# A change to a kernel

A Trainium2 kernel in Tile. Each change is traced through the code before it is run; then its result is given, and at the end why.

## The inputs

From the reference program:

~~~python
D_MODEL = 2048
BATCH = 1
SEQ = 512
DEPTH = 1
CTX_LEN = 256
GRID_W = 64
MIX_WIDTH = D_MODEL
MLSTM_HEAD_DIM = 128
MLSTM_HEADS = (MIX_WIDTH // 2) // MLSTM_HEAD_DIM
MLSTM_WIDTH = MLSTM_HEADS * MLSTM_HEAD_DIM
MLSTM_CHUNK = 128
DIFF_V_DIM = 128
DIFF_QK_DIM = DIFF_V_DIM // 2
DIFF_HEADS = (MIX_WIDTH - MLSTM_WIDTH) // DIFF_V_DIM
DIFF_WIDTH = DIFF_HEADS * DIFF_V_DIM
ROPE_FREQS = DIFF_QK_DIM // 4
ROPE_BASE = 10000.0
Q_BLOCK = 128
D_FF = 5632
CONV_W = 3
N_MOD = 6
EPS = 1e-6
OFF_MQ = 0
OFF_MK = MLSTM_WIDTH
OFF_MV = 2 * MLSTM_WIDTH
OFF_MO = 3 * MLSTM_WIDTH
OFF_MG = 4 * MLSTM_WIDTH
OFF_DQ = OFF_MG + 4 * MLSTM_HEADS
OFF_DK = OFF_DQ + DIFF_HEADS * 2 * DIFF_QK_DIM
OFF_DV = OFF_DK + DIFF_HEADS * 2 * DIFF_QK_DIM
IN_COLS = OFF_DV + DIFF_WIDTH
kernel_name = "hybrid_mlstm_diffattn_convffn_dit_block"
~~~

The reference program's inputs, by name, type and shape:

~~~text
x: float32 [1, 512, 2048]
c: float32 [1, 2048]
ctx: float32 [1, 256, 2048]
c_ctx: float32 [2048]
w_mod: float32 [1, 2048, 12288]
b_mod: float32 [1, 12288]
g_pre_mix: float32 [1, 2048]
g_post_mix: float32 [1, 2048]
w_in: float32 [1, 2048, 7200]
b_gate: float32 [1, 4, 8]
conv_qk_w: float32 [1, 3, 2048]
conv_qk_b: float32 [1, 2048]
g_mlstm: float32 [1, 1024]
lambda_q1: float32 [1, 64]
lambda_k1: float32 [1, 64]
lambda_q2: float32 [1, 64]
lambda_k2: float32 [1, 64]
g_diff: float32 [1, 128]
w_out: float32 [1, 2048, 2048]
g_pre_ffn: float32 [1, 2048]
g_post_ffn: float32 [1, 2048]
w_up: float32 [1, 2048, 11264]
conv_ffn_w: float32 [1, 3, 11264]
conv_ffn_b: float32 [1, 11264]
w_down: float32 [1, 5632, 2048]
~~~

## The kernel

This version passes the check below. Parts that the changes do not touch are left out, as marked.

~~~python
from contextlib import ExitStack
import concourse.bass as bass
import concourse.tile as tile
from concourse import mybir
F32 = mybir.dt.float32
F32R = mybir.dt.float32r
AF = mybir.ActivationFunctionType
ALU = mybir.AluOpType
AX = mybir.AxisListType
PSUM = bass.MemoryType.PSUM
DRAM = bass.MemoryType.DRAM
P = 128
D = 2048
KT = 16
TL = 512
TC = 256
TA = TL + TC
NH = 8
# ... lines 19 to 22 left out
QS = 64 ** -0.5
KS = 128 ** -0.5
MQ, MK, MV, MO, DQ, DK, DV = 0, 8, 16, 24, 32, 40, 48
MG = 56
# ... lines 27 to 29 left out
MIXG = [[0, 1, 2, 3], [8, 9, 10, 11], [4, 5, 12, 13], [6, 7, 14, 15]]
# ... lines 31 to 36 left out
    return out, off
COLS, NCOLS = _cols([
    ("c2", 32), ("bA", 32), ("gpm", 16),
    ("bg", 1), ("cqk", 64), ("gml", 8), ("gdf", 1), ("cff", 88 * 4), ("lam", 256),
])
# ... lines 42 to 50 stand in the diff
        his, los = [], []
        if act:
            bh, bl = self.act("wact"), self.act("wact")
        for j in range(n // 512):
            if j % 2 == 0:
                w = min(1024, n - j * 512)
                raw = self.p_raw.tile([P, 1024], F32, tag="raw", name="raw")
                self.nc.sync.dma_start(raw[:, :w], src[:, j * 512:j * 512 + w])
            if act:
                hi, lo = bh[:, j, :], bl[:, j, :]
            else:
                hi = self.p_w.tile([P, 512], F32R, tag="whi", name="whi")
                lo = self.p_w.tile([P, 512], F32R, tag="wlo", name="wlo")
# ... lines 64 to 68 left out
            return his[p][:, q:q + w], los[p][:, q:q + w]
        return get
    def act(self, name):
        return self.p_act.tile([P, 4, 512], F32R, tag="act", name=name)
    def split(self, hi, lo, src):
# ... lines 74 to 80 stand in the diff
    def setup(self, ctx):
        nc, tc, I = self.nc, self.tc, self.I
        e = ctx.enter_context
        self.p_c = e(tc.tile_pool(name="const", bufs=1))
        self.p_slot = e(tc.tile_pool(name="slots", bufs=30))
        self.p_act = e(tc.tile_pool(name="acts", bufs=8))
        self.p_raw = e(tc.tile_pool(name="raw", bufs=3))
        self.p_w = e(tc.tile_pool(name="w", bufs=4))
        self.p_s = e(tc.tile_pool(name="small", bufs=2))
        self.ps_mm = e(tc.tile_pool(name="ps_mm", bufs=2, space=PSUM))
        self.ps_cx = e(tc.tile_pool(name="ps_cx", bufs=1, space=PSUM))
        self.ps_big = e(tc.tile_pool(name="ps_big", bufs=1, space=PSUM))
        self.ps_sm = e(tc.tile_pool(name="ps_sm", bufs=3, space=PSUM))
        self.dram = e(tc.tile_pool(name="scr", bufs=1, space=DRAM))
# ... lines 95 to 98 left out
        self.ident = self.T("ident")
        self.ones = self.T("ones")
        self.mhalf = self.p_c.tile([P, 8], F32, name="mhalf")
        nc.vector.memset(self.mhalf, -0.5)
    def C(self, n):
        a, b = COLS[n]
        return self.cols[:, a:b]
    def T(self, n):
        a, b = TABS[n]
        return self.tabs[:, a:b]
# ... lines 109 to 112 left out
    def rms_bcast(self, xs, w, name):
        nc = self.nc
        def tmp(n):
            return self.p_st.tile([P, 512], F32, tag=n, name=name + n, bufs=2 if n in ("rsq", "rrb") else 1)
        acc = tmp("racc")
        for k in range(KT):
            if k == 0:
                nc.scalar.activation(acc[:, :w], xs[0], AF.Square)
            else:
                sq = tmp("rsq")
                nc.scalar.activation(sq[:, :w], xs[k], AF.Square)
                nc.vector.tensor_tensor(acc[:, :w], acc[:, :w], sq[:, :w], ALU.add)
# ... lines 125 to 157 stand in the diff
                                self.C("gpm")[:, kt:kt + 1], ALU.add, ALU.mult)
    def modulate_in(self, kt, which, x, rb, w, hi, lo):
        nc = self.nc
        s = self.modc[:, kt, 2 + which:3 + which]
        sh = self.modc[:, kt, which:which + 1]
        nc.vector.tensor_tensor(x, x, rb[:, :w], ALU.mult)
        nc.scalar.activation(hi, x, AF.Identity, bias=sh, scale=s)
        nc.vector.tensor_scalar(x, x, s, sh, ALU.mult, ALU.add)
        nc.vector.tensor_tensor(lo, x, hi.bitcast(F32), ALU.subtract)
    def modb_steps(self):
        nc, I = self.nc, self.I
        for q in range(4):
            for cc in range(4):
                acc = self.slot("macc")
                for kg in range(4):
                    for j in range(4):
                        if j % 2 == 0:
                            raw = self.p_raw.tile([P, 1024], F32, tag="raw", name="raw")
                            nc.sync.dma_start(raw, I["wmB"][q, cc, kg, :, j * 512:(j + 2) * 512])
                        kc = kg * 4 + j
                        c = self.c1[:, kc:kc + 1]
                        r = raw[:, j % 2 * 512:(j % 2 + 1) * 512]
                        if kc == 0:
                            nc.vector.tensor_scalar(acc, r, c, None, ALU.mult)
                        else:
# ... lines 183 to 200 stand in the diff
        self.modc = pc.tile([P, KT, 4], F32, name="modc_sb")
        self.bA1 = pc.tile([P, KT], F32, name="bA1")
        self.c1 = pc.tile([P, KT], F32, name="c1")
# ... lines 204 to 210 stand in the diff
        nc.scalar.activation(l2, l2, AF.Exp)
        nc.vector.tensor_tensor(self.nlam, l2[:, 1:2], l2[:, 0:1], ALU.subtract)
        nc.vector.tensor_scalar(self.nlam, self.nlam, -LAM_INIT, None, ALU.add)
        self.steps = self.modb_steps()
        self.nstep = 0
        self.mix = [None] * KT
        self.mix_d = self.dram.tile([KT, P, TL], F32, name="mix_d")
# ... lines 218 to 253 stand in the diff
            next(self.steps, None)
    def lat_tile(self, m):
        ps, _ = self.proj(m, False)
        self.acc[m] = self.slot("acc")
        self.nc.scalar.copy(self.acc[m], ps)
    def spill(self, ms):
        for m in ms:
            self.nc.gpsimd.dma_start(self.acc_d[m], self.acc.pop(m))
    def startup(self):
        nc, I = self.nc, self.I
        self.csil = self.p_st.tile([P, KT, 32], F32, name="csil", bufs=1)
        c2 = self.C("c2").rearrange("p (k j) -> p k j", j=2)
        th = self.p_st.tile([P, KT, 2], F32, name="cth", bufs=1)
        nc.scalar.activation(th, c2, AF.Tanh, scale=0.5)
# ... lines 268 to 277 left out
        rb = self.rms_bcast(xs, TL, "rx")
        self.ah = [self.act("lhi") for _ in range(4)]
        self.al = [self.act("llo") for _ in range(4)]
        def prep(kt):
            self.mod_a(kt)
            hi, lo = self.hl(kt)
            self.modulate_in(kt, 0, xs[kt], rb, TL, hi, lo)
        for kt in range(KB):
# ... lines 286 to 291 stand in the diff
                    for kt in range((kb + 1) * KB + half * KB // 2, (kb + 1) * KB + (half + 1) * KB // 2):
                        prep(kt)
                for j in range(6):
                    m = FIRST[half * 6 + j]
                    n += 1
                    if n % 5 < 2:
                        ps = self.ps_mm.tile([P, 512], F32, tag="mm", name="mm0")
                    else:
                        ps = self.ps_sm.tile([P, 512], F32, tag="sm", name="mm0")
                    for k2 in range(KB):
                        self.mm3(ps, *get((j * KB + k2) * P, P), *self.hl(kb * KB + k2), k2 == 0, k2 == KB - 1)
                    if kb == 0:
                        self.acc[m] = self.slot("acc")
# ... lines 305 to 322 stand in the diff
    def proj(self, m, with_ctx):
        get = self.load_w(self.I["w1"][m], 2048)
        psl = self.ps_mm.tile([P, 512], F32, tag="mm", name="mm")
        psc = None
        if with_ctx:
            psc = self.ps_cx.tile([P, 512], F32, tag="cx", name="cx")[:, :TC]
# ... lines 329 to 338 stand in the diff
        nc = self.nc
        pa = self.p_at1
        self.cos = self.slot("cos")
        self.sin = self.slot("sin")
# ... lines 343 to 345 left out
        c = self.C("cqk").rearrange("p (a b) -> p a b", b=4)
        nc.vector.tensor_scalar(self.cw[:, 0:8, :], c[:, 0:8, :], 0.5, None, ALU.mult)
        nc.vector.tensor_scalar(self.cw[:, 8:16, :], c[:, 8:16, :], 0.5 * KS, None, ALU.mult)
        self.gml = pa.tile([P, 8], F32, name="gml")
# ... lines 350 to 367 stand in the diff
                nc.vector.tensor_copy(dst[0:8, 0:TC], gc[r:r + 8, :])
                nc.vector.tensor_copy(dst[0:8, TC:TA], gl[r:r + 8, :])
                nc.vector.tensor_copy(dst[32:40, 0:TL], gl[r + 32:r + 40, :])
                nc.vector.tensor_copy(dst[32:40, TL:TA], gc[r + 32:r + 40, :])
# ... lines 372 to 402 left out
            W_ = F_
# ... lines 404 to 406 left out
            nc.vector.tensor_tensor(v3(S_), v3(I_), bc(ml), ALU.subtract)
            nc.vector.tensor_scalar(S_[0:8, 0:P], S_[0:8, 0:P], dl[0:8, 1:2], None, ALU.add)
            nc.vector.tensor_scalar(S_[32:40, TA - P:TA], S_[32:40, TA - P:TA], dl[32:40, 4:5], None, ALU.add)
            nc.scalar.activation(S_, S_, AF.Exp)
# ... lines 411 to 416 stand in the diff
            self.flcol = pa.tile([P, 6, 2, 8], F32, name="flcol")
# ... lines 418 to 461 stand in the diff
        w = self.cw[:, 8 + h, :]
        self.conv3(k[:, 0:TC], psc, w, TC)
# ... lines 464 to 542 stand in the diff
            po = self.ps_sm.tile([P, 512], F32, tag="sm", name="o")
            js = slice(j * P, (j + 1) * P)
# ... lines 545 to 557 stand in the diff
            nc.vector.reciprocal(den, den)
# ... lines 559 to 572 stand in the diff
        nc.vector.stream_shuffle(t, src, [i ^ 16 for i in range(32)])
# ... lines 574 to 634 stand in the diff
        else:
            self.mix[k] = t
    def junk(self):
        return self.p_s.tile([P, P], F32, tag="junk", name="junk", bufs=1)
    def get_mix(self, k):
        if self.mix[k] is None:
            self.mix[k] = self.slot("mixr")
            self.nc.sync.dma_start(self.mix[k], self.mix_d[k])
        return self.mix[k]
    def nat_unit(self, get, acts, tt, y, cc, first, pool, tag):
        nc = self.nc
        ts = slice(tt * P, (tt + 1) * P)
# ... lines 647 to 652 stand in the diff
        else:
            nc.vector.tensor_tensor(y[tt][cc], ps, y[tt][cc], ALU.add)
    def nat_group(self, wsrc, acts, y, first, pool, tag):
        for cc in range(4):
            get = self.load_w(wsrc(cc), 2048)
            for tt in range(4):
                self.nat_unit(get, acts, tt, y, cc, first, pool, tag)
    def nat_last(self, wsrc, acts, y, pool, tag, n_act, each, post):
        gets = [self.load_w(wsrc(cc), 2048, act=cc < n_act) for cc in range(4)]
        for tt in range(4):
            for cc in range(4):
                self.nat_unit(gets[cc], acts, tt, y, cc, False, pool, tag)
# ... lines 665 to 671 stand in the diff
    def stat(self, ss, cc, t):
        self.nc.scalar.activation(self.junk5(), t, AF.Square, accum_out=ss[:, cc:cc + 1])
    def junk5(self):
        return self.p_x.tile([P, 512], F32, tag="junk5", name="junk5", bufs=2)
    def stat_done(self, ss):
        r = self.p_s.tile([P, 1], F32, tag="rs1", name="rs1")
        self.nc.vector.reduce_sum(r, ss, axis=AX.X)
        self.rstd(r, r, 1, 1.0 / D)
        return r
    def load_row(self, g):
        out = []
        for cc in range(4):
            t = self.p_x.tile([P, 512], F32, tag="row", name="row", bufs=12)
            self.nc.sync.dma_start(t, self.gg_d[g:g + 1, cc * 512:(cc + 1) * 512].broadcast_to([P, 512]))
            out.append(t)
# ... lines 687 to 695 stand in the diff
        def each(tt, cc):
            self.stat(ssy[tt], cc, y[tt][cc])
            nc.vector.tensor_tensor(y[tt][cc], y[tt][cc], rows[0][cc], ALU.mult)
        def post(tt):
# ... lines 700 to 702 left out
            for cc in range(4):
                xn = self.slot("xn")
                cs = slice(cc * 512, (cc + 1) * 512)
                nc.sync.dma_start(xn, I["xn"][tt, :, cs])
                nc.vector.scalar_tensor_tensor(xn, y[tt][cc], r, xn, ALU.mult, ALU.add)
                self.stat(ss, cc, xn)
                nc.gpsimd.dma_start(self.x1_d[tt, :, cs], xn)
                xs.append(xn)
            r2 = self.stat_done(ss)
# ... lines 712 to 728 stand in the diff
            ts = slice(tt * P, (tt + 1) * P)
# ... lines 730 to 736 stand in the diff
        get = self.load_w(self.I["wu"][m], 2048)
        ps = self.ps_mm.tile([P, 512], F32, tag="mm", name="mm")
        for kt in range(KT):
            self.mm3(ps, *get(kt * P, P), *self.hl(kt), kt == 0, kt == KT - 1)
# ... lines 741 to 747 stand in the diff
        self.y = y = [[None] * 4 for _ in range(4)]
        rows = []
        ssy = [self.new_ss() for _ in range(4)]
        def each(tt, cc):
            self.stat(ssy[tt], cc, y[tt][cc])
            nc.vector.tensor_tensor(y[tt][cc], y[tt][cc], rows[cc], ALU.mult)
        def post(tt):
            r = self.stat_done(ssy[tt])
            for cc in range(4):
                x1 = self.slot("x1")
                cs = slice(cc * 512, (cc + 1) * 512)
# ... lines 759 to 787 left out
def kernel(**inputs):
# ... lines 789 to 792 left out
    A = {k: np.asarray(v) for k, v in inputs.items()}
# ... lines 794 to 815 left out
    wo = A["w_out"][0].reshape(KT, P, 4, 512)[np.array(MIXG)]
# ... lines 817 to 830 left out
    bg = np.zeros((P,), f32)
# ... lines 832 to 838 left out
    cf = np.concatenate([A["conv_ffn_w"][0], A["conv_ffn_b"][0][None]], axis=0)
# ... lines 840 to 859 left out
    rope = np.stack([np.tile(np.cos(ang).T, (2, 1)), np.tile((np.sin(ang) * sgn).T, (2, 1))])
    arrays["rope"] = con(rope.astype(f32))
    nc = bacc.Bacc("TRN2", target_bir_lowering=False, num_devices=1)
    I = {}
# ... lines 864 to 871 left out
~~~

## The check

Each version is built for the chip and then run in the instruction-level simulator with its race detector on. The run must end, and the outputs must be finite and agree with the reference within bounds. A version can fail by a data race, a semaphore race, a deadlock, NaN or inf, wrong values, a read of memory that it has not written, or a refusal by the build. The simulator fills memory that was never written with NaN and refuses most reads of bytes that still belong to an earlier tile. Tile gives a tile its slot at its first write; tiles of one tag take their slots in the order in which the code first writes them, while other ready work may be reordered; a deadlock over slots is found when the kernel is built.

## Change 1, to the kernel above

~~~diff
--- before.py
+++ after.py
@@ -42,9 +42,37 @@
 TABS, NTABS = _cols([
     ("ident", 128), ("mf", 128), ("mb", 128), ("ones", 128), ("sel", 2),
 ])
+class Head:
+    pass
 class Prog:
     def __init__(self, tc, I, out):
         self.tc, self.nc, self.I, self.out = tc, tc.nc, I, out
+        self.pin = False
+        self.ntick = 0
+        self.later = []
+        self.queues = ([], [])
+    def mm(self, *a, **k):
+        return self.pe(self.nc.tensor.matmul(*a, **k))
+    def tr(self, out, in_, ident):
+        return self.pe(self.nc.tensor.transpose(out, in_, ident))
+    def pe(self, ins):
+        if self.pin:
+            self.tc.keep_in_program_order(ins)
+        return ins
+    def tick(self):
+        if not self.pin:
+            return
+        self.ntick += 1
+        while self.later and self.later[0][0] <= self.ntick:
+            self.later.pop(0)[1]()
+        q = self.queues[self.ntick % 2]
+        if q and next(q[0], True):
+            q.pop(0)
+    def defer(self, n, fn):
+        if self.pin:
+            self.later.append((self.ntick + n, fn))
+        else:
+            fn()
     def slot(self, name, dt=F32):
         return self.p_slot.tile([P, 512], dt, tag="slot", name=name)
     def load_w(self, src, n, act=False):
@@ -74,7 +102,7 @@
         self.nc.scalar.copy(hi, src)
         self.nc.vector.tensor_tensor(lo, src, hi.bitcast(F32), ALU.subtract)
     def mm3(self, ps, whi, wlo, ahi, alo, start, stop):
-        mm = self.nc.tensor.matmul
+        mm = self.mm
         mm(ps, whi, ahi, start=start, stop=False)
         mm(ps, whi, alo, start=False, stop=False)
         mm(ps, wlo, ahi, start=False, stop=stop)
@@ -125,33 +153,33 @@
         n = w // P
         pss = self.ps_sm.tile([P, 512], F32, tag="sm", name=name + "_ss")
         for j in range(n):
-            nc.tensor.matmul(pss[:, j:j + 1], acc[:, j * P:(j + 1) * P], self.ones[:, 0:1], start=True, stop=True)
+            self.mm(pss[:, j:j + 1], acc[:, j * P:(j + 1) * P], self.ones[:, 0:1], start=True, stop=True)
         r = self.p_s.tile([P, 4], F32, tag="r4", name=name + "_r")
         self.rstd(r[:, :n], pss[:, :n], n, 1.0 / D)
         dg = tmp("rdg")
         for j in range(n):
             nc.vector.tensor_scalar(dg[:, j * P:(j + 1) * P], self.ident, r[:, j:j + 1], None, ALU.mult)
         psb = self.ps_sm.tile([P, 512], F32, tag="sm", name=name + "_b")
-        nc.tensor.matmul(psb[:, :w], self.ones, dg[:, :w], start=True, stop=True)
+        self.mm(psb[:, :w], self.ones, dg[:, :w], start=True, stop=True)
         rb = tmp("rrb")
         nc.scalar.copy(rb[:, :w], psb[:, :w])
         return rb
     def mod_a(self, kt):
         nc, I = self.nc, self.I
         ps = self.ps_big.tile([P, 1024], F32, tag="big", name="mod")
-        for half in range(2):
-            raw = self.p_mr.tile([P, 2048], F32, tag="mraw", name="mraw")
-            nc.sync.dma_start(raw, I["wmA"][kt, :, half * 2048:(half + 1) * 2048])
-            for j in range(8):
-                kc = half * 8 + j
+        for half in range(4):
+            raw = self.p_mr.tile([P, 1024], F32, tag="mraw", name="mraw")
+            nc.sync.dma_start(raw, I["wmA"][kt, :, half * 1024:(half + 1) * 1024])
+            for j in range(4):
+                kc = half * 4 + j
                 q = kc % 4
-                nc.tensor.matmul(ps[32 * q:32 * q + 32, :256], self.csil[:, kc, :], raw[:, j * 256:(j + 1) * 256],
+                self.mm(ps[32 * q:32 * q + 32, :256], self.csil[:, kc, :], raw[:, j * 256:(j + 1) * 256],
                                  start=kc < 4, stop=kc >= 12, skip_group_check=True, tile_position=(0, 32 * q))
         res = self.p_st.tile([P, 256], F32, tag="mres", name="mres")
         nc.scalar.copy(res[:, :256], ps[:, :256])
         pc = self.ps_cx.tile([P, 512], F32, tag="cx", name="modc")
-        nc.tensor.matmul(pc[:, 0:2], res[:, 0:128], self.T("sel"), start=True, stop=True)
-        nc.tensor.matmul(pc[:, 2:4], res[:, 128:256], self.T("sel"), start=True, stop=True)
+        self.mm(pc[:, 0:2], res[:, 0:128], self.T("sel"), start=True, stop=True)
+        self.mm(pc[:, 2:4], res[:, 128:256], self.T("sel"), start=True, stop=True)
         a = self.C("bA")
         nc.vector.tensor_scalar(self.modc[:, kt, 0:2], pc[:, 0:2], a[:, 2 * kt:2 * kt + 1], None, ALU.add)
         nc.vector.tensor_scalar(self.modc[:, kt, 2:4], pc[:, 2:4], self.bA1[:, kt:kt + 1],
@@ -183,18 +211,21 @@
                             nc.vector.scalar_tensor_tensor(acc, r, c, acc, ALU.mult, ALU.add)
                     if kg < 3:
                         yield
-                pc = self.ps_sm.tile([P, 512], F32, tag="sm", name="modr")
-                cs = slice(cc * 512, (cc + 1) * 512)
-                rb = self.slot("rb")
-                nc.gpsimd.dma_start(rb[0:1, :], I["rows"][q:q + 1, cs])
-                nc.tensor.matmul(pc[0:1, :], self.ones[:, 0:1], acc, start=True, stop=True)
-                nc.vector.tensor_tensor(rb[0:1, :], pc[0:1, :], rb[0:1, :], ALU.add)
-                if q != 1:
-                    rg = self.slot("rg")
-                    nc.gpsimd.dma_start(rg[0:1, :], I["rows"][4 + q:5 + q, cs])
-                    nc.vector.scalar_tensor_tensor(rb[0:1, :], rb[0:1, :], 1.0 if q == 2 else 0.0, rg[0:1, :], ALU.add, ALU.mult)
-                nc.gpsimd.dma_start(self.gg_d[q:q + 1, cs], rb[0:1, :])
+                self.defer(12, lambda q=q, cc=cc, acc=acc: self.modb_row(q, cc, acc))
                 yield
+    def modb_row(self, q, cc, acc):
+        nc, I = self.nc, self.I
+        pc = self.ps_sm.tile([P, 512], F32, tag="sm", name="modr")
+        cs = slice(cc * 512, (cc + 1) * 512)
+        rb = self.slot("rb")
+        nc.gpsimd.dma_start(rb[0:1, :], I["rows"][q:q + 1, cs])
+        self.mm(pc[0:1, :], self.ones[:, 0:1], acc, start=True, stop=True)
+        nc.vector.tensor_tensor(rb[0:1, :], pc[0:1, :], rb[0:1, :], ALU.add)
+        if q != 1:
+            rg = self.slot("rg")
+            nc.gpsimd.dma_start(rg[0:1, :], I["rows"][4 + q:5 + q, cs])
+            nc.vector.scalar_tensor_tensor(rb[0:1, :], rb[0:1, :], 1.0 if q == 2 else 0.0, rg[0:1, :], ALU.add, ALU.mult)
+        nc.gpsimd.dma_start(self.gg_d[q:q + 1, cs], rb[0:1, :])
     def phase_in(self):
         nc, I = self.nc, self.I
         pc = self.p_c
@@ -204,7 +235,7 @@
         self.nlam = pc.tile([P, 1], F32, name="nlam")
         self.gg_d = self.dram.tile([4, D], F32, name="gg_d")
         lam = self.C("lam").rearrange("p (a b) -> p a b", b=64)
-        lt = self.p_s.tile([P, 2, 64], F32, tag="lt", name="lt", bufs=1)
+        lt = self.slot("lt")[:, :128].rearrange("p (a b) -> p a b", b=64)
         l2 = self.p_s.tile([P, 2], F32, tag="l2", name="l2")
         nc.vector.tensor_tensor(lt, lam[:, 0::2, :], lam[:, 1::2, :], ALU.mult)
         nc.vector.reduce_sum(l2, lt, axis=AX.X)
@@ -218,36 +249,42 @@
         self.acc_d = self.dram.tile([48, P, TL], F32, name="acc_d")
         self.acc = {}
         with self.tc.tile_pool(name="start", bufs=2) as self.p_st, \
-                self.tc.tile_pool(name="mraw", bufs=3) as self.p_mr:
+                self.tc.tile_pool(name="mraw", bufs=4) as self.p_mr:
             self.startup()
+            self.spill([b + h for h in (1, 2, 3) for b in (MQ, MO, DQ)])
+            self.context()
             for base in (MQ, MO, DQ):
                 self.lat_tile(base + 4)
-            self.spill([b + h for h in (1, 2, 3, 4) for b in (MQ, MO, DQ)])
-            self.context()
+            self.spill([b + 4 for b in (MQ, MO, DQ)])
         with self.tc.tile_pool(name="at1", bufs=1) as self.p_at1, \
                 self.tc.tile_pool(name="cst", bufs=2) as self.p_cst, \
                 self.tc.tile_pool(name="a3", bufs=14) as self.p_a3:
             self.attn_setup()
-            psl, psc = self.proj(MG, True)
-            self.gates(psl, psc)
+            self.pin = True
+            self.gates_in(*self.proj(MG, True))
+            self.queues[0].append(self.gates())
             for h in range(NH):
-                for base in (MQ, MO, DQ):
-                    if h >= 5:
+                if h >= 5:
+                    for base in (MQ, MO, DQ):
                         self.lat_tile(base + h)
-                    elif h >= 1:
+                elif h >= 1:
+                    for base in (MQ, MO, DQ):
                         t = self.slot("accr")
-                        nc.gpsimd.dma_start(t, self.acc_d[base + h])
+                        nc.sync.dma_start(t, self.acc_d[base + h])
                         self.acc[base + h] = t
-                self.mlstm_qko(h)
-                if h % 2 == 0:
-                    self.step(48)
-                self.mlstm_k(h, *self.proj(MK + h, True))
-                self.mlstm_v(h, *self.proj(MV + h, True))
-                self.mlstm_rest(h)
-                self.diff_q(h)
-                self.diff_k(h, *self.proj(DK + h, True))
-                self.diff_v(h, *self.proj(DV + h, True))
-                self.diff_rest(h)
+                hd = Head()
+                self.diff_q(hd, h)
+                self.diff_k(hd, h, *self.proj(DK + h, True))
+                self.diff_v(hd, h, *self.proj(DV + h, True))
+                self.queues[1].append(self.diff_rest(hd, h))
+                self.mlstm_qo(hd, h)
+                self.mlstm_k(hd, h, *self.proj(MK + h, True))
+                self.mlstm_v(hd, h, *self.proj(MV + h, True))
+                self.queues[0].append(self.mlstm_rest(hd, h))
+            self.phase_out_1()
+            while self.queues[0] or self.queues[1] or self.later:
+                self.tick()
+            self.pin = False
     def step(self, limit):
         if self.nstep < limit:
             self.nstep += 1
@@ -286,6 +323,8 @@
             prep(kt)
         n = 0
         for kb in range(NKB):
+            if kb == 4:
+                self.context_stats()
             for half in range(2):
                 get = self.load_w(I["w0"][kb, half], 1536)
                 if kb + 1 < NKB:
@@ -305,18 +344,19 @@
                         nc.scalar.copy(self.acc[m], ps)
                     else:
                         nc.vector.tensor_tensor(self.acc[m], ps, self.acc[m], ALU.add)
+    def context_stats(self):
+        nc, I = self.nc, self.I
+        self.cxs = []
+        for k in range(0, KT, 2):
+            t = self.p_st.tile([P, 512], F32, tag="cT", name="cT", bufs=8)
+            nc.sync.dma_start(t.rearrange("p (k t) -> p k t", k=2), I["cT"][k // 2])
+            self.cxs += [t[:, :TC], t[:, TC:]]
+        self.rbc = self.rms_bcast(self.cxs, TC, "rc")
     def context(self):
-        nc, I = self.nc, self.I
-        cxs = []
-        for k in range(0, KT, 2):
-            t = self.slot("cT")
-            nc.sync.dma_start(t.rearrange("p (k t) -> p k t", k=2), I["cT"][k // 2])
-            cxs += [t[:, :TC], t[:, TC:]]
-        rbc = self.rms_bcast(cxs, TC, "rc")
         self.chl = []
         for kt in range(KT):
             t = self.slot("chl", F32R)
-            self.modulate_in(kt, 1, cxs[kt], rbc, TC, t[:, :TC], t[:, TC:])
+            self.modulate_in(kt, 1, self.cxs[kt], self.rbc, TC, t[:, :TC], t[:, TC:])
             self.chl.append(t)
     def hl(self, kt):
         return self.ah[kt // 4][:, kt % 4, :], self.al[kt // 4][:, kt % 4, :]
@@ -329,10 +369,13 @@
         for g in range(4):
             for kt in range(4 * g, 4 * g + 4):
                 self.mm3(psl, *get(kt * P, P), *self.hl(kt), kt == 0, kt == KT - 1)
+                if kt % 2 == 1:
+                    self.tick()
             if with_ctx:
                 for kt in range(4 * g, 4 * g + 4):
                     c = self.chl[kt]
                     self.mm3(psc, *get(kt * P, P), c[:, :TC], c[:, TC:], kt == 0, kt == KT - 1)
+                self.tick()
         self.step(48)
         return psl, psc
     def attn_setup(self):
@@ -350,18 +393,21 @@
         nc.vector.tensor_scalar(self.gml, self.C("gml"), 0.5, None, ALU.mult)
         self.gdf = pa.tile([P, 1], F32, name="gdf")
         nc.vector.tensor_scalar(self.gdf, self.C("gdf"), 1.0 - LAM_INIT, None, ALU.mult)
-    def gates(self, psl, psc):
+    def gates_in(self, psl, psc):
+        nc = self.nc
+        bg = self.C("bg")
+        self.gl, self.gc = self.slot("g_lat"), self.slot("g_ctx")[:, :TC]
+        nc.scalar.activation(self.gl, psl, AF.Identity, bias=bg)
+        nc.scalar.activation(self.gc, psc, AF.Identity, bias=bg)
+    def gates(self):
         nc = self.nc
         R = 40
-        bg = self.C("bg")
         pg = self.p_s
+        gl, gc = self.gl, self.gc
         if True:
             def g(name):
                 return self.p_a3.tile([R, TA], F32, tag="a3", name=name)
             I_, F_, L_, b_, M_ = g("g_i"), g("g_f"), g("g_l"), g("g_b"), g("g_m")
-            gl, gc = self.slot("g_lat"), self.slot("g_ctx")[:, :TC]
-            nc.scalar.activation(gl, psl, AF.Identity, bias=bg)
-            nc.scalar.activation(gc, psc, AF.Identity, bias=bg)
             nc.vector.memset(I_, 0.0)
             nc.vector.memset(F_, 0.0)
             for dst, r in ((I_, 0), (F_, 64)):
@@ -411,6 +457,18 @@
             nc.scalar.activation(dl, dl, AF.Exp)
             nc.vector.tensor_tensor(b_, b_, M_, ALU.add)
             nc.scalar.activation(b_, b_, AF.Exp, scale=-1.0)
+            self.row_d = self.dram.tile([2, 2, NH, TL], F32, name="row_d")
+            self.dec_d = self.dram.tile([2, NH, 6], F32, name="dec_d")
+            for i, t in enumerate((M_, W_)):
+                nc.gpsimd.dma_start(self.row_d[i, 0], t[0:8, TC:TA])
+                nc.gpsimd.dma_start(self.row_d[i, 1], t[32:40, 0:TL])
+            nc.gpsimd.dma_start(self.dec_d[0], dl[0:8, :])
+            nc.gpsimd.dma_start(self.dec_d[1], dl[32:40, :])
+            self.dec = self.p_at1.tile([P, 2, NH, 6], F32, name="dec")
+            nc.gpsimd.dma_start(self.dec.rearrange("p a b c -> p (a b c)"),
+                                self.dec_d.rearrange("a b c -> (a b c)").unsqueeze(0).broadcast_to([P, 96]))
+            for _ in range(9):
+                yield
             pa = self.p_at1
             self.acol = pa.tile([P, 6, 2, 8], F32, name="acol")
             self.wscol = pa.tile([P, 6, 2, 8], F32, name="wscol")
@@ -418,44 +476,29 @@
             for src, dst in ((I_, self.acol), (S_, self.wscol), (b_, self.flcol)):
                 ps = self.ps_sm.tile([P, 512], F32, tag="sm", name="gt")
                 for j in range(6):
-                    nc.tensor.transpose(ps[:, j * R:(j + 1) * R], src[:, j * P:(j + 1) * P], self.ident[:R, :R])
+                    self.tr(ps[:, j * R:(j + 1) * R], src[:, j * P:(j + 1) * P], self.ident[:R, :R])
                 pv = ps[:, :6 * R].rearrange("p (a b) -> p a b", b=R)
                 for d in range(2):
                     nc.scalar.copy(dst[:, :, d, :], pv[:, :, 32 * d:32 * d + 8])
-            self.row_d = self.dram.tile([2, 2, NH, TL], F32, name="row_d")
-            self.dec_d = self.dram.tile([2, NH, 6], F32, name="dec_d")
-            for i, t in enumerate((M_, W_)):
-                nc.gpsimd.dma_start(self.row_d[i, 0], t[0:8, TC:TA])
-                nc.gpsimd.dma_start(self.row_d[i, 1], t[32:40, 0:TL])
-            nc.gpsimd.dma_start(self.dec_d[0], dl[0:8, :])
-            nc.gpsimd.dma_start(self.dec_d[1], dl[32:40, :])
-            self.dec = pa.tile([P, 2, NH, 6], F32, name="dec")
-            nc.gpsimd.dma_start(self.dec.rearrange("p a b c -> p (a b c)"),
-                                self.dec_d.rearrange("a b c -> (a b c)").unsqueeze(0).broadcast_to([P, 96]))
+                yield
     def conv3(self, dst, src, w, n):
         nc = self.nc
         nc.scalar.activation(dst, src, AF.Identity, bias=w[:, 3:4], scale=w[:, 1:2])
         nc.vector.scalar_tensor_tensor(dst[:, 1:n], src[:, 0:n - 1], w[:, 0:1], dst[:, 1:n], ALU.mult, ALU.add)
         nc.vector.scalar_tensor_tensor(dst[:, 0:n - 1], src[:, 1:n], w[:, 2:3], dst[:, 0:n - 1], ALU.mult, ALU.add)
-    def mlstm_qko(self, h):
+    def mlstm_qo(self, hd, h):
         nc = self.nc
         q = self.slot("q")
         self.conv3(q, self.acc.pop(MQ + h), self.cw[:, h, :], TL)
         th = self.slot("qth")
         nc.scalar.activation(th, q, AF.Tanh)
         nc.vector.scalar_tensor_tensor(q, th, 1.0, q, ALU.add, ALU.mult)
-        self.q = q
+        hd.q = q
         to = self.acc.pop(MO + h)
         nc.scalar.activation(to, to, AF.Tanh, scale=0.5)
         nc.vector.tensor_scalar(to, to, 1.0, self.gml[:, h:h + 1], ALU.add, ALU.mult)
-        self.to = to
-        self.mrow, self.wrow = [], []
-        for d in range(2):
-            for i, lst in ((0, self.mrow), (1, self.wrow)):
-                t = self.slot("row")
-                nc.gpsimd.dma_start(t, self.row_d[i, d, h:h + 1, :].broadcast_to([P, TL]))
-                lst.append(t)
-    def mlstm_k(self, h, psl, psc):
+        hd.to = to
+    def mlstm_k(self, hd, h, psl, psc):
         nc = self.nc
         k = self.p_a3.tile([P, 774], F32, tag="a3", name="k")
         th = self.p_a3.tile([P, 774], F32, tag="a3", name="kth")
@@ -464,79 +507,88 @@
         self.conv3(k[:, TC:TA], psl, w, TL)
         nc.scalar.activation(th[:, :TA], k[:, :TA], AF.Tanh, scale=1.0 / KS)
         nc.vector.scalar_tensor_tensor(k[:, :TA], th[:, :TA], 1.0, k[:, :TA], ALU.add, ALU.mult)
-        self.k = k
-        parts = self.tr6(k, "kt")
-        self.kw = []
-        for d in range(2):
-            t = self.p_a3.tile([P, 774], F32, tag="a3", name="kw")
-            self.kw.append(t[:, :TA].rearrange("p (c d) -> p c d", d=P))
-        for a0, n, pv in parts:
-            for d, a, b, s in ((0, 0, 5, 0), (1, 0, 2, 4), (1, 3, 6, 1)):
-                lo, hi = max(a, a0), min(b, a0 + n)
-                if lo < hi:
-                    nc.vector.tensor_tensor(self.kw[d][:, lo:hi, :], pv[:, lo - a0:hi - a0, :],
-                                            self.wscol[:, s + lo - a:s + hi - a, d, h:h + 1].broadcast_to([P, hi - lo, P]),
-                                            ALU.mult)
+        hd.k = k
     def tr6(self, src, name):
         out = []
         for a, n in ((0, 4), (4, 2)):
             ps = self.ps_sm.tile([P, 512], F32, tag="sm", name=name)
             for j in range(n):
-                self.nc.tensor.transpose(ps[:, j * P:(j + 1) * P], src[:, (a + j) * P:(a + j + 1) * P], self.ident)
+                self.tr(ps[:, j * P:(j + 1) * P], src[:, (a + j) * P:(a + j + 1) * P], self.ident)
             out.append((a, n, ps[:, :n * P].rearrange("p (c d) -> p c d", d=P)))
         return out
-    def v_nat(self, psl, psc, w):
-        nc = self.nc
+    def v_in(self, psl, psc):
         vt = self.p_a3.tile([P, 774], F32, tag="a3", name="vt")
-        nc.scalar.copy(vt[:, 0:TC], psc)
-        nc.scalar.copy(vt[:, TC:TA], psl)
+        self.nc.scalar.copy(vt[:, 0:TC], psc)
+        self.nc.scalar.copy(vt[:, TC:TA], psl)
+        return vt
+    def v_nat(self, vt, w):
         v = self.p_a3.tile([P, 6, 129], F32, tag="a3", name="v")
         for a, n, pv in self.tr6(vt, "vtp"):
-            nc.scalar.copy(v[:, a:a + n, 0:P], pv)
+            self.nc.scalar.copy(v[:, a:a + n, 0:P], pv)
         if w > P:
-            nc.vector.memset(v[:, :, P:P + 1], 1.0)
+            self.nc.vector.memset(v[:, :, P:P + 1], 1.0)
         return v
-    def mlstm_v(self, h, psl, psc):
-        self.v = self.v_nat(psl, psc, 129)
-    def mlstm_rest(self, h):
-        nc = self.nc
-        q, k, v = self.q, self.k, self.v
-        C = []
+    def mlstm_v(self, hd, h, psl, psc):
+        hd.v = self.v_in(psl, psc)
+    def mlstm_rest(self, hd, h):
+        nc = self.nc
+        q, k = hd.q, hd.k
+        mrow, wrow = [], []
         for d in range(2):
-            kw = self.kw[d]
-            c = self.p_cst.tile([P, 4, 129], F32, tag="cst", name="cst")
-            order = (2, 3, 4, 5) if d == 0 else (5, 4, 3, 2)
-            ps = self.ps_sm.tile([P, 512], F32, tag="sm", name="st")
-            nc.tensor.matmul(ps[:, :129], kw[:, 0, :], v[:, 0, :], start=True, stop=False)
-            nc.tensor.matmul(ps[:, :129], kw[:, 1, :], v[:, 1, :], start=False, stop=True)
-            nc.scalar.copy(c[:, 0, :], ps[:, :129])
-            for i in range(3):
-                blk = order[i]
-                col = blk if d == 0 else blk - 2
-                ps = self.ps_sm.tile([P, 512], F32, tag="sm", name="st")
-                nc.tensor.matmul(ps[:, :129], kw[:, blk, :], v[:, blk, :], start=True, stop=True)
-                nc.vector.scalar_tensor_tensor(c[:, i + 1, :], c[:, i, :], self.dec[:, d, h, col:col + 1],
-                                               ps[:, :129], ALU.mult, ALU.add)
-            C.append(c)
-        pss = self.ps_sm.tile([P, 512], F32, tag="sm", name="s")
-        for j in range(4):
-            nc.tensor.matmul(pss[:, j * P:(j + 1) * P], k[:, TC + j * P:TC + (j + 1) * P], q[:, j * P:(j + 1) * P],
-                             start=True, stop=True)
-        pw, qw = [], []
+            for i, lst in ((0, mrow), (1, wrow)):
+                t = self.slot("row")
+                nc.sync.dma_start(t, self.row_d[i, d, h:h + 1, :].broadcast_to([P, TL]))
+                lst.append(t)
         for d in range(2):
-            w = self.mrow[d]
+            w = mrow[d]
             m = self.T("mf") if d == 0 else self.T("mb")
             for j in range(4):
                 col = 2 + j if d == 0 else j
-                nc.vector.scalar_tensor_tensor(w[:, j * P:(j + 1) * P], self.mrow[d][:, j * P:(j + 1) * P],
-                                               self.acol[:, col, d, h:h + 1], m,
-                                               ALU.subtract, ALU.max)
+                nc.vector.scalar_tensor_tensor(w[:, j * P:(j + 1) * P], w[:, j * P:(j + 1) * P],
+                                               self.acol[:, col, d, h:h + 1], m, ALU.subtract, ALU.max)
             nc.scalar.activation(w, w, AF.Exp, scale=-1.0)
-            nc.vector.tensor_tensor(w, pss, w, ALU.mult)
-            pw.append(w)
-            t = self.wrow[d]
-            nc.gpsimd.tensor_tensor(t, q, t, ALU.mult)
-            qw.append(t)
+            nc.gpsimd.tensor_tensor(wrow[d], q, wrow[d], ALU.mult)
+        parts = self.tr6(k, "kt")
+        kw = []
+        for d in range(2):
+            t = self.p_a3.tile([P, 774], F32, tag="a3", name="kw")
+            kw.append(t[:, :TA].rearrange("p (c d) -> p c d", d=P))
+        for a0, n, pv in parts:
+            for d, a, b, s in ((0, 0, 5, 0), (1, 0, 2, 4), (1, 3, 6, 1)):
+                lo, hi = max(a, a0), min(b, a0 + n)
+                if lo < hi:
+                    nc.vector.tensor_tensor(kw[d][:, lo:hi, :], pv[:, lo - a0:hi - a0, :],
+                                            self.wscol[:, s + lo - a:s + hi - a, d, h:h + 1].broadcast_to([P, hi - lo, P]),
+                                            ALU.mult)
+        yield
+        v = self.v_nat(hd.v, 129)
+        yield
+        pss = self.ps_sm.tile([P, 512], F32, tag="sm", name="s")
+        for j in range(4):
+            self.mm(pss[:, j * P:(j + 1) * P], k[:, TC + j * P:TC + (j + 1) * P], q[:, j * P:(j + 1) * P],
+                    start=True, stop=True)
+        for d in range(2):
+            nc.vector.tensor_tensor(mrow[d], pss, mrow[d], ALU.mult)
+        yield
+        C = [self.p_cst.tile([P, 4, 129], F32, tag="cst", name="cst") for _ in range(2)]
+        ps = self.ps_sm.tile([P, 512], F32, tag="sm", name="st")
+        for d in range(2):
+            o = ps[:, d * 129:(d + 1) * 129]
+            self.mm(o, kw[d][:, 0, :], v[:, 0, :], start=True, stop=False)
+            self.mm(o, kw[d][:, 1, :], v[:, 1, :], start=False, stop=True)
+        for d in range(2):
+            nc.scalar.copy(C[d][:, 0, :], ps[:, d * 129:(d + 1) * 129])
+        yield
+        for d in range(2):
+            blks = (2, 3, 4) if d == 0 else (5, 4, 3)
+            ps = self.ps_sm.tile([P, 512], F32, tag="sm", name="st")
+            for i, blk in enumerate(blks):
+                self.mm(ps[:, i * 129:(i + 1) * 129], kw[d][:, blk, :], v[:, blk, :], start=True, stop=True)
+            for i, blk in enumerate(blks):
+                col = blk if d == 0 else blk - 2
+                nc.vector.scalar_tensor_tensor(C[d][:, i + 1, :], C[d][:, i, :], self.dec[:, d, h, col:col + 1],
+                                               ps[:, i * 129:(i + 1) * 129], ALU.mult, ALU.add)
+            yield
         hn = self.slot("hn")
         ss = self.p_s.tile([P, 4], F32, tag="hss", name="hss")
         for j in range(4):
@@ -545,13 +597,12 @@
             for d in range(2):
                 o = po[:, d * 129:(d + 1) * 129]
                 st = j if d == 0 else 3 - j
-                nc.tensor.matmul(o, pw[d][:, js], v[:, 2 + j, :], start=True, stop=False)
-                nc.tensor.matmul(o, qw[d][:, js], C[d][:, st, :], start=False, stop=True)
+                self.mm(o, mrow[d][:, js], v[:, 2 + j, :], start=True, stop=False)
+                self.mm(o, wrow[d][:, js], C[d][:, st, :], start=False, stop=True)
             den = self.p_s.tile([P, 2], F32, tag="den", name="den")
             fl = self.p_s.tile([P, 2], F32, tag="fl", name="fl")
             nc.vector.tensor_copy(fl[:, 0:1], self.flcol[:, 2 + j, 0, h:h + 1])
             nc.vector.tensor_copy(fl[:, 1:2], self.flcol[:, j, 1, h:h + 1])
-            pd = po[:, 128:387:129]
             pd = po[:, :258].rearrange("p (a b) -> p a b", b=129)[:, :, 128]
             nc.vector.scalar_tensor_tensor(den, pd, -1.0, fl, ALU.mult, ALU.max)
             nc.vector.tensor_tensor(den, pd, den, ALU.max)
@@ -559,14 +610,18 @@
             nc.scalar.activation(hn[:, js], po[:, 0:P], AF.Copy, scale=den[:, 0:1])
             nc.vector.scalar_tensor_tensor(hn[:, js], po[:, 129:257], den[:, 1:2], hn[:, js], ALU.mult, ALU.add)
             nc.scalar.activation(self.junk(), hn[:, js], AF.Square, accum_out=ss[:, j:j + 1])
+            yield
         self.rstd(ss, ss, 4, 1.0 / P)
         h3 = hn.rearrange("p (a b) -> p a b", b=P)
         nc.vector.tensor_tensor(h3, h3, ss.unsqueeze(2).broadcast_to([P, 4, P]), ALU.mult)
+        yield
+        yield
         pt = self.ps_sm.tile([P, 512], F32, tag="sm", name="ht")
         for j in range(4):
-            nc.tensor.transpose(pt[:, j * P:(j + 1) * P], hn[:, j * P:(j + 1) * P], self.ident)
-        nc.vector.tensor_tensor(self.to, pt, self.to, ALU.mult)
-        self.put_mix(h, self.to)
+            self.tr(pt[:, j * P:(j + 1) * P], hn[:, j * P:(j + 1) * P], self.ident)
+        nc.vector.tensor_tensor(hd.to, pt, hd.to, ALU.mult)
+        self.put_mix(h, hd.to)
+        yield
     def rope(self, dst, src):
         nc = self.nc
         t = self.slot("rot")
@@ -574,61 +629,90 @@
         nc.vector.tensor_tensor(t, t, self.sin, ALU.mult)
         nc.vector.tensor_tensor(dst, src, self.cos, ALU.mult)
         nc.vector.tensor_tensor(dst, dst, t, ALU.add)
-    def diff_q(self, h):
-        a = self.acc.pop(DQ + h)
-        self.rope(a, a)
-        self.dq = a
-    def diff_k(self, h, psl, psc):
+    def diff_q(self, hd, h):
+        hd.dq = self.acc.pop(DQ + h)
+        self.rope(hd.dq, hd.dq)
+    def diff_k(self, hd, h, psl, psc):
         nc = self.nc
         k = self.p_a3.tile([P, 774], F32, tag="a3", name="dk")
         nc.scalar.copy(k[:, 0:TC], psc)
         nc.scalar.copy(k[:, TC:TA], psl)
         self.rope(k[:, TC:TA], k[:, TC:TA])
-        self.dk = k
-    def diff_v(self, h, psl, psc):
-        self.dv = self.v_nat(psl, psc, P)
-    def diff_rest(self, h):
-        nc = self.nc
-        q, k, v = self.dq, self.dk, self.dv
+        hd.dk = k
+    def diff_v(self, hd, h, psl, psc):
+        hd.dv = self.v_in(psl, psc)
+    def diff_rest(self, hd, h):
+        nc = self.nc
+        q, k = hd.dq, hd.dk
         on = self.slot("on")
         ss = self.p_s.tile([P, 4], F32, tag="oss", name="oss")
-        for t in range(4):
+        st = {}
+        def score(t, c):
+            if c == 0:
+                st[t] = ([], self.p_s.tile([P, 2], F32, tag="z", name="z", bufs=3),
+                         self.p_s.tile([P, 2], F32, tag="mx", name="mx", bufs=3))
+            pr, z, mx = st[t]
+            cs = slice(64 * c, 64 * c + 64)
             ts = slice(t * P, (t + 1) * P)
-            pr = []
-            z = self.p_s.tile([P, 2], F32, tag="z", name="z")
-            mx = self.p_s.tile([P, 2], F32, tag="mx", name="mx")
-            for c in range(2):
-                cs = slice(64 * c, 64 * c + 64)
-                ps = self.ps_big.tile([P, 1024], F32, tag="big", name="sc")
-                nc.tensor.matmul(ps[:, 0:512], q[cs, ts], k[cs, 0:512], start=True, stop=True)
-                nc.tensor.matmul(ps[:, 512:TA], q[cs, ts], k[cs, 512:TA], start=True, stop=True)
-                nc.vector.reduce_max(mx[:, c:c + 1], ps[:, :TA], axis=AX.X)
-                nc.vector.tensor_scalar(mx[:, c:c + 1], mx[:, c:c + 1], -QS, None, ALU.mult)
-                p = self.p_a3.tile([P, 774], F32, tag="a3", name="p")
-                nc.scalar.activation(p[:, :TA], ps[:, :TA], AF.Exp, bias=mx[:, c:c + 1], scale=QS, accum_out=z[:, c:c + 1])
-                pr.append(p)
-            rz = self.p_s.tile([P, 2], F32, tag="rz", name="rz")
-            cf = self.p_s.tile([P, 1], F32, tag="cf", name="cf")
-            nc.vector.reciprocal(rz, z)
-            nc.vector.scalar_tensor_tensor(cf, rz[:, 1:2], z[:, 0:1], self.nlam, ALU.mult, ALU.mult)
-            nc.vector.scalar_tensor_tensor(pr[0][:, :TA], pr[1][:, :TA], cf, pr[0][:, :TA], ALU.mult, ALU.add)
+            ps = self.ps_big.tile([P, 1024], F32, tag="big", name="sc")
+            self.mm(ps[:, 0:512], q[cs, ts], k[cs, 0:512], start=True, stop=True)
+            self.mm(ps[:, 512:TA], q[cs, ts], k[cs, 512:TA], start=True, stop=True)
+            nc.vector.reduce_max(mx[:, c:c + 1], ps[:, :TA], axis=AX.X)
+            nc.vector.tensor_scalar(mx[:, c:c + 1], mx[:, c:c + 1], -QS, None, ALU.mult)
+            p = self.p_a3.tile([P, 774], F32, tag="a3", name="p")
+            nc.scalar.activation(p[:, :TA], ps[:, :TA], AF.Exp, bias=mx[:, c:c + 1], scale=QS, accum_out=z[:, c:c + 1])
+            pr.append(p)
+            if c == 1:
+                rz = self.p_s.tile([P, 2], F32, tag="rz", name="rz", bufs=3)
+                cf = self.p_s.tile([P, 1], F32, tag="cf", name="cf")
+                nc.vector.reciprocal(rz, z)
+                nc.vector.scalar_tensor_tensor(cf, rz[:, 1:2], z[:, 0:1], self.nlam, ALU.mult, ALU.mult)
+                nc.vector.scalar_tensor_tensor(pr[0][:, :TA], pr[1][:, :TA], cf, pr[0][:, :TA], ALU.mult, ALU.add)
+                st[t] = (pr[0], rz)
+        def ptr(t):
+            p, rz = st[t]
             pT = self.p_a3.tile([P, 774], F32, tag="a3", name="pT")
-            for a, n, pv in self.tr6(pr[0], "pt"):
+            for a, n, pv in self.tr6(p, "pt"):
                 nc.scalar.copy(pT[:, a * P:(a + n) * P].rearrange("p (c d) -> p c d", d=P), pv)
+            st[t] = (pT, rz)
+        def pv(t):
+            pT, rz = st.pop(t)
+            ts = slice(t * P, (t + 1) * P)
             po = self.ps_sm.tile([P, 512], F32, tag="sm", name="do")
             for j in range(6):
-                nc.tensor.matmul(po[:, :P], pT[:, j * P:(j + 1) * P], v[:, j, 0:P], start=j == 0, stop=j == 5)
+                self.mm(po[:, :P], pT[:, j * P:(j + 1) * P], v[:, j, 0:P], start=j == 0, stop=j == 5)
             nc.scalar.activation(on[:, ts], po[:, :P], AF.Copy, scale=rz[:, 0:1])
             nc.scalar.activation(self.junk(), on[:, ts], AF.Square, accum_out=ss[:, t:t + 1])
+        score(0, 0)
+        yield
+        v = self.v_nat(hd.dv, P)
+        yield
+        score(0, 1)
+        yield
+        for t in range(1, 4):
+            score(t, 0)
+            yield
+            ptr(t - 1)
+            yield
+            score(t, 1)
+            yield
+            pv(t - 1)
+            yield
+        ptr(3)
+        yield
+        pv(3)
         self.rstd(ss, ss, 4, 1.0 / P)
         o3 = on.rearrange("p (a b) -> p a b", b=P)
         nc.vector.tensor_tensor(o3, o3, ss.unsqueeze(2).broadcast_to([P, 4, P]), ALU.mult)
+        yield
+        yield
         pt = self.ps_sm.tile([P, 512], F32, tag="sm", name="ot")
         for j in range(4):
-            nc.tensor.transpose(pt[:, j * P:(j + 1) * P], on[:, j * P:(j + 1) * P], self.ident)
+            self.tr(pt[:, j * P:(j + 1) * P], on[:, j * P:(j + 1) * P], self.ident)
         m = self.slot("mixd")
         nc.scalar.activation(m, pt, AF.Copy, scale=self.gdf)
         self.put_mix(8 + h, m)
+        yield
     def put_mix(self, k, t):
         if k % 8 < 6:
             self.nc.gpsimd.dma_start(self.mix_d[k], t)
@@ -647,6 +731,8 @@
         ps = pool.tile([P, 512], F32, tag=tag, name="nat")
         for j in range(4):
             self.mm3b(ps, acts[0][j][:, ts], acts[1][j][:, ts], *get(j * 512, 512), j == 0, j == 3)
+            if j % 2 == 1:
+                self.tick()
         if first:
             y[tt][cc] = self.slot("y")
             nc.scalar.copy(y[tt][cc], ps)
@@ -665,7 +751,7 @@
                 each(tt, cc)
             post(tt)
     def mm3b(self, ps, ahi, alo, whi, wlo, start, stop):
-        mm = self.nc.tensor.matmul
+        mm = self.mm
         mm(ps, ahi, whi, start=start, stop=False)
         mm(ps, ahi, wlo, start=False, stop=False)
         mm(ps, alo, whi, start=False, stop=stop)
@@ -687,9 +773,22 @@
         return out
     def new_ss(self):
         return self.p_s.tile([P, 4], F32, tag="ss4", name="ss4", bufs=4)
+    def mix_acts(self, g):
+        hi, lo = self.act("mhi"), self.act("mlo")
+        for j, k in enumerate(MIXG[g]):
+            self.split(hi[:, j, :], lo[:, j, :], self.get_mix(k))
+        return [hi[:, j, :] for j in range(4)], [lo[:, j, :] for j in range(4)]
+    def phase_out_1(self):
+        self.y = [[None] * 4 for _ in range(4)]
+        nxt = self.mix_acts(0)
+        for g in range(3):
+            cur = nxt
+            if g < 2:
+                nxt = self.mix_acts(g + 1)
+            self.nat_group(lambda cc: self.I["wo"][cc, g], cur, self.y, g == 0, self.ps_mm, "mm")
     def phase_out(self):
         nc, I = self.nc, self.I
-        self.y = y = [[None] * 4 for _ in range(4)]
+        y = self.y
         self.x1_d = self.dram.tile([4, P, D], F32, name="x1_d")
         rows = {}
         ssy = [self.new_ss() for _ in range(4)]
@@ -712,17 +811,10 @@
             for cc in range(4):
                 nc.vector.scalar_tensor_tensor(y[tt][cc], xs[cc], r2, rows[2][cc], ALU.mult, ALU.mult)
                 nc.vector.tensor_tensor(y[tt][cc], y[tt][cc], rows[1][cc], ALU.add)
-        for g in range(4):
-            hi, lo = self.act("mhi"), self.act("mlo")
-            for j, k in enumerate(MIXG[g]):
-                self.split(hi[:, j, :], lo[:, j, :], self.get_mix(k))
-            acts = ([hi[:, j, :] for j in range(4)], [lo[:, j, :] for j in range(4)])
-            if g < 3:
-                self.nat_group(lambda cc: I["wo"][cc, g], acts, y, g == 0, self.ps_mm, "mm")
-            else:
-                for q in (0, 1, 2):
-                    rows[q] = self.load_row(q)
-                self.nat_last(lambda cc: I["wo"][cc, g], acts, y, self.ps_mm, "mm", 3, each, post)
+        acts = self.mix_acts(3)
+        for q in (0, 1, 2):
+            rows[q] = self.load_row(q)
+        self.nat_last(lambda cc: I["wo"][cc, 3], acts, y, self.ps_mm, "mm", 3, each, post)
         self.ah = [self.act("hhi") for _ in range(4)]
         self.al = [self.act("hlo") for _ in range(4)]
         for tt in range(4):
@@ -730,7 +822,7 @@
             for cc in range(4):
                 pt = self.ps_sm.tile([P, 512], F32, tag="sm", name="xt")
                 for j in range(4):
-                    nc.tensor.transpose(pt[:, j * P:(j + 1) * P], y[tt][cc][:, j * P:(j + 1) * P], self.ident)
+                    self.tr(pt[:, j * P:(j + 1) * P], y[tt][cc][:, j * P:(j + 1) * P], self.ident)
                 pt = pt.rearrange("p (a b) -> p a b", b=P)
                 self.split(self.ah[cc][:, :, ts], self.al[cc][:, :, ts], pt)
     def up(self, m):
@@ -741,7 +833,8 @@
         u = self.p_x.tile([P, 512], F32, tag="u", name="u", bufs=4)
         c = self.C("cff").rearrange("p (a b) -> p a b", b=4)
         self.conv3(u, ps, c[:, m, :], TL)
-        self.step(64)
+        if m >= 12:
+            self.step(64)
         return u
     def phase_ffn(self):
         nc, I = self.nc, self.I
~~~

### Trace

1. Hunks in order.
 - Class `Head`; `Prog` gains `mm`, `tr`, `pe`, `tick`, `defer` and two generator queues.
 - `mm3`, `rms_bcast`, `mod_a`: matmuls go through `self.mm`; `mraw` becomes four 1024-wide tiles.
 - `modb_steps`: the row tail moves to `modb_row`, deferred by 12 ticks.
 - `lt` moves to tag `slot`.
 - `phase_in`: new order, generators queued, `phase_out_1` called inside the attention pools, one `self.step(48)` line removed.
 - `context_stats`: `cT` moves to `p_st`, 8 buffers.
 - `proj`: ticks added.
 - `gates` is split, and its DMAs precede its transposes.
 - `mlstm_*`, `diff_*`: state per head, with yields.
 - `nat_unit`: ticks; `mm3b` uses `self.mm`.
 - `phase_out`: groups 0 to 2 move to `phase_out_1`.
 - `up`: `step(64)` only for `m >= 12`.

2. `mod_a`: does the narrower raw change the contraction? Four trips give `kc = half * 4 + j` from 0 to 15, and each raw holds 4 × 256 columns. `kc < 4` starts and `kc >= 12` stops each quadrant. The Trainium skill's PSUM page puts a first matmul's clear on the written quadrants only, so the four column tiles do not clear each other. Closed.

3. Space. Start phase, visible tiles: `cT` 16384, `mraw` 16384, `csil` 2048, `racc` 2048, `rsq` 4096, `rdg` 2048, `rrb` 4096, `mres` 2048, `cth` 128, so 49280 bytes. The later phase holds `a3` at 14 × 3104 = 43456 (3096 padded to a multiple of 32), `cst` at 4160, and about 2 KB in `at1`. The two are near equal, and `lt` leaves the small pool. Some allocations are in omitted lines, so the total cannot be formed.

4. `context_stats` runs at `kb == 4`. `w0` loads 1536 columns, which is 6 × KB × 128, so KB = 2 and there are 8 trips: it does run. `rrb` has two buffers, one for `rx` and one for `rc`. `self.cxs` and `self.rbc` are read in `context()` while `p_st` is still open. Closed.

5. Tick counts: could a generator be read from before its data exists? A context projection ticks 8 + 4 = 12, so 6 per queue; a latent one gives 4 per queue. `gates` needs 13 calls, `mlstm_rest` 14, `diff_rest` 20. Gates starts in DK(0) and its calls 10 to 12 fill `acol`, `wscol`, `flcol` by the end of DV(0). `mlstm_rest(0)` is queued after MV(0). Each head gives each queue at least 24 calls, so no backlog forms. `row_d` and `dec` are written in the first call of gates. Closed.

6. `mix_acts(2)` reads mixes 4, 5, 12, 13. At `phase_out_1` only head 7 has unfinished work, so all of those were stored to `mix_d` earlier in program order. Group 0 gives 16 units × 2 ticks, 16 calls per queue: enough for the 14 of `mlstm_rest(7)` and the 8 left of `diff_rest(7)`. Mixes 6, 7, 14, 15 are used only in `phase_out`. Closed.

7. Can tag `slot` with 30 slots deadlock? At the first call of `mlstm_rest(h-1)` in head h ≤ 4: `chl` 16, cos and sin 2, `accr` 3, `q` and `to` 2, the earlier `dq` and `on` 2, rows 4, deferred `macc` 1. That is 30, which fits exactly. At the last DK tick, `q` and `dq` are gone: 28, then `rb` and `rg` make 30. Heads 5 to 7 create their `acc` tiles one projection at a time; the first row write there sees about 28. In `phase_out_1` `y` grows gradually, and `chl`, cos and sin are free. No count above 30 appears.

8. Tag `a3`, 14 slots. The busiest point is early DK(h): `dk`, `v`, up to three `p`, `pT`, `k`, two `kw`, `vt`, `v`: about 11. Tag `act`: the 8 latent tiles end with MV(7), so mix tiles may follow. Closed.

9. PSUM: the first `st` tile holds two two-matmul groups in one bank. The second `start` clears the bits of the first, but the first group is already complete, and bits rather than data are cleared. The later `st` groups are single matmuls. Closed.

10. The removed line `if h % 2 == 0: self.step(48)`: do the remaining calls still finish rows 0, 1 and 2? `modb_steps` yields after `kg` 0, 1, 2 and once after the row tail, so a `(q, cc)` unit takes 4 steps. Rows 0 to 2 are 12 units, 48 steps. `step` calls `next` once.

11. Visible callers before `phase_out`: only `proj`. Three latent tiles of head 4 give 3, MG gives 1, eight heads with DK, DV, MK, MV give 32, and heads 5 to 7 with three latent tiles give 9: 45. `startup` computes its 12 tiles directly with `mm3` and its printed lines do not step. Before the change heads 0, 2, 4, 6 added 4, giving 49, capped at 48. Now `nstep` ends at 45.

12. Does the tail catch up? `nat_unit` calls `tick`, not `step`. The loop `while self.queues[0] or self.queues[1] or self.later` flushes only deferred rows already registered. Step 44 ends unit 10 (q=2, cc=2); step 45 runs only `kg` = 0 of unit 11. Its `defer` is never reached.

13. `phase_out` then runs `for q in (0, 1, 2): rows[q] = self.load_row(q)`. For q = 2 and cc = 3 it reads `gg_d[2:3, 1536:2048]`. The sole visible writer is `modb_row`'s `nc.gpsimd.dma_start(self.gg_d[q:q + 1, cs], rb[0:1, :])`, for that unit issued only once `up` steps again, after this read. Tile can add no dependency on a write that comes later in program order. The bytes were never written and hold NaN; `rows[2][3]` would carry them into `y` through `scalar_tensor_tensor(... rows[2][cc] ...)`.

14. Lines 268 to 277 and 759 to 787 are left out; the verdict rests on the printed callers.

15. `up` with `m >= 12` would finish rows 2 and 3 later, too late for the row 2 read. The new `keep_in_program_order` is a builder call whose body is not printed.

16. Weighing: the slot count is tight but fits, and the queue counts close. The missing three steps are certain on every schedule. The forecast is a read of scratch DRAM that was never written, met at the row 2 load; the NaN in `y` would be its consequence.

Verdict before the run: it reads memory that it has not written, or goes out of bounds (chance of passing: 6 in 100).

### Result

The version produced NaN or inf.

~~~text
NonfiniteError: gg_d_97 has 65536 nan elements, 100%
~~~

## Trying a fix

Steps 12 and 13 found this. The message's 65536 elements are 128 × 512, one `load_row` piece of `gg_d`, and 100% NaN fits the wholly unwritten row 2, `cc` = 3. The repair must supply steps 46 to 48 before `phase_out_1`, while deferred rows still flush.

~~~diff
--- before.py
+++ after.py
@@ -282,4 +282,6 @@
                 self.mlstm_v(hd, h, *self.proj(MV + h, True))
                 self.queues[0].append(self.mlstm_rest(hd, h))
+            while self.nstep < 48:
+                self.step(48)
             self.phase_out_1()
             while self.queues[0] or self.queues[1] or self.later:
~~~

Three steps finish unit 11 and register `modb_row` while `pin` holds; its 12 ticks pass within the first six units of `phase_out_1`, so the row 2 store precedes the load. The accumulator is already open from step 45. `rb` and `rg` need two slots, when the 16 `chl` are free, whereas restoring the old line would shift the tight counts in the heads. A numeric fault hidden behind the NaN remains possible. Chance of passing: 88 in 100.

The patched version passed the check.

The run confirms that the three missing steps were the fault that stopped the check; the patched version was not run on a chip. The patch cures it: the last piece of row 2 is now written before its load. It takes these three steps together after the heads, where the removed line had spread its calls over heads 0, 2, 4 and 6. "before `phase_out_1`" is not the only place: calls in `phase_out` ahead of `load_row` would do, since with `pin` false `defer` runs at once.

## Why change 1 failed

The rule is that a read of scratch memory is ordered only after writes that stand earlier in program order, so every step that writes a piece has to be taken before its load. That the load of the last piece of row 2 stood before its write rests on the printed code; the NaN fill rests on the stated check. The deleted calls in the heads had protected row 2. By inference, a chip would multiply by whatever the scratch held.

The trace in hindsight. The forecast was right about the failure and its cause, but the check recorded it as NaN or inf, not under the verdict's class of a read of memory that was not written. Steps 10 to 13 decided it. The report came at `gg_d` itself, ahead of the `y` that step 16 named as its consequence. Step 11's count takes it that no left-out line that runs before the load calls `step`, lines 268 to 277 among them; the result supports it. The space total in step 3 and the builder call in step 15 were left open; the patched version, which differs by two lines, passes, so neither stopped the build or the run there.

To carry over. When a change removes or moves calls that advance a generator which writes scratch memory, recount the remaining calls against the steps needed before the first read of each piece; a final loop that flushes deferred work does not supply steps that were never taken.
